# A change to a kernel

A Trainium2 kernel in raw Bass. Each change is traced through the code before it is run; then its result is given, and at the end why.

## The inputs

From the reference program:

~~~python
D_MODEL = 1024
BATCH = 1
SEQ = 512
DEPTH = 1
CHUNK = 64
Q_BLOCK = 128
HEAD_DIM = 64
H_FOX = 8
H_CHK = 8
W_FOX = H_FOX * HEAD_DIM
W_CHK = H_CHK * HEAD_DIM
LEFT_CHUNKS = 8
MAX_REL = 128
N_REL = 2 * MAX_REL + 1
N_BRANCH = 2
D_FF = 4 * D_MODEL
EPS = 1e-6
NEG = -1e30
N_IN = 3 * W_FOX + H_FOX + 3 * W_CHK + N_BRANCH * D_MODEL
SPLITS = tuple(np.cumsum([W_FOX, W_FOX, W_FOX, H_FOX, W_CHK, W_CHK, W_CHK]).tolist())
DEPTH_2 = 2
N_EVEN = (DEPTH_2 + 1) // 2
N_ODD = DEPTH_2 // 2
DN_ALPHA = (2.0 * DEPTH_2) ** 0.25
DN_BETA = (8.0 * DEPTH_2) ** -0.25
LN_EPS = 1e-5
RMS_EPS = 1e-6
GLA_HEADS = 4
GLA_DK = 64
GLA_DV = 128
GLA_GATE_RANK = 16
GLA_TAU = 16.0
GLA_QK = GLA_HEADS * GLA_DK
GLA_V = GLA_HEADS * GLA_DV
GLA_SPLITS = (GLA_QK, GLA_QK, GLA_V, GLA_V, GLA_GATE_RANK)
GLA_IN = sum(GLA_SPLITS)
GLA_OFFSETS = tuple(int(o) for o in np.cumsum(GLA_SPLITS)[:-1])
RW_HEADS = 8
RW_N = 64
RW_W = RW_HEADS * RW_N
RW_DECAY_RANK = 64
RW_A_RANK = 64
RW_GATE_RANK = 160
def setup_inputs(seed=0):
    out = dict(first_inputs(seed))
    for name, value in second_inputs(seed + 1).items():
        if name != "x":
            out[name + "_2"] = value
    return out
def setup_inputs(seed=0):
    import zlib
    import numpy as np
    out = dict(_drawn_inputs(seed))
    spreads = {}
    factors = {'norm1': 7.732,
     'norm2': 3.188,
     'gla_gate_b_2': 7.721,
     'gla_norm_g_2': 8.0,
     'rwkv_w2_2': 2.979,
     'rwkv_a0_2': 8.0,
     'rwkv_k_k_2': 8.0,
     'rwkv_k_a_2': 8.0,
     'rwkv_r_k_2': 3.261,
     'rwkv_ln_g_2': 8.0,
     'rwkv_ln_b_2': 8.0,
     'mla_q_norm_g_2': 8.0,
     'mla_w_q_b_2': 3.131,
     'mla_kv_norm_g_2': 8.0}
    for name, (base, spread) in spreads.items():
        noise = np.random.default_rng([zlib.crc32(name.encode()), seed]).standard_normal(out[name].shape)
        drawn = base * np.exp(spread * noise) if base else spread * noise
        out[name] = __import__('jax').numpy.asarray(drawn.astype(out[name].dtype))
    for name, factor in factors.items():
        out[name] = (out[name] * factor).astype(out[name].dtype)
    return out
~~~

## The kernel

This version passes the check below. Parts that the changes do not touch are left out, as marked.

~~~python
import math
from contextlib import ExitStack
import numpy as np
import concourse.bass as bass
from concourse import mybir
F32 = mybir.dt.float32
F32R = mybir.dt.float32r
BF16 = mybir.dt.bfloat16
I32 = mybir.dt.int32
ACT = mybir.ActivationFunctionType
ALU = mybir.AluOpType
AX = mybir.AxisListType
P = 128
T = 512
D = 1024
KD = D // P
NT = T // P
HD = 64
# ... lines 19 to 22 left out
RNCH = T // RC
# ... lines 24 to 32 left out
    def __init__(self, sem):
        self.sem, self.base = sem, 0
    def at(self, n):
        return self.sem, n + self.base
class Chain:
    def __init__(self, eng, signal, before=0):
        self.eng, self.counter, self.before, self.n = eng, signal, before, 0
    def link(self, instruction):
        self.n += 1
        instruction.then_inc(self.counter.sem, 1)
        self.eng.wait_ge(*self.counter.at(self.n + self.before))
class Core:
    def __init__(self, nc, ctx):
        self.nc, self.ctx, self.counters, self.stage_no, self.named = nc, ctx, {}, 0, 0
    def sb(self, ctx, name, shape, dtype=F32, side="left"):
        return ctx.enter_context(self.nc.sbuf_tensor(f"{name}_{self.stage_no}", shape, dtype, side=side))
    def alias(self, name, shape, dtype, at):
        return self.nc.alloc_sbuf_tensor_at(f"{name}_{self.stage_no}", shape, dtype, offset=at)
# ... lines 51 to 71 left out
def constants(core, A):
    nc, ctx = core.nc, core.ctx
    core.x = core.sb(ctx, "x", [P, KD, T])
    core.ident = core.sb(ctx, "ident", [P, P])
    core.ones = core.sb(ctx, "ones", [P, 32])
    core.mean_ones = core.sb(ctx, "mean_ones", [P, P])
    core.head_ones = core.sb(ctx, "head_ones", [P, P])
    core.centre = core.sb(ctx, "centre", [P, P])
    core.head_ident = core.sb(ctx, "head_ident", [P, HD])
    core.chunk_mask = core.sb(ctx, "chunk_mask", [P, P], BF16)
    core.tri = core.sb(ctx, "tri", [P, 2, P])
    core.in_chunk = core.sb(ctx, "in_chunk", [P, CPT, HD])
    core.scan_keep = core.sb(ctx, "scan_keep", [P, T])
    core.pick_pair_head = core.sb(ctx, "pick_pair_head", [P, 4, P])
    core.of_own_half = core.sb(ctx, "of_own_half", [P, HD])
# ... lines 87 to 97 left out
    places, at = [], 0
# ... lines 99 to 104 left out
    core.places, core.row_tiles = places, -(-at // P)
    core.vec = core.sb(ctx, "vec", [P, core.row_tiles * P])
    core.v = {name: core.vec[:, at:at + n] for name, _, at, n in places}
# ... lines 108 to 143 left out
    core.AH = core.sb(ctx, "act_hi", [P, KD, T], F32R)
    core.AL = core.sb(ctx, "act_lo", [P, KD, T], F32R)
class Span:
    def __init__(self, signal, n):
        self.sem, self.before = signal.sem, signal.base
        signal.base += n
    def at(self, n):
        return self.sem, n + self.before
class Load:
    def __init__(self, n, kt, pieces, width, room):
        self.n, self.kt, self.pieces, self.width, self.room = n, kt, pieces, width, room
class Part:
    def __init__(self, weights, g, n, load):
        self.weights, self.g, self.n, self.load = weights, g, n, load
        assert n <= KD * P
# ... lines 159 to 162 left out
class PairPart(Part):
    def __init__(self, weights, g, n, pair, which):
        super().__init__(weights, g, n, pair.loads[which in "cd"])
        self.pair, self.which = pair, which
    def raw_there(self):
        w, i = self.weights, self.pair.i
        first, second = (w.landed_at(load) for load in self.pair.loads)
# ... lines 170 to 176 left out
    def __init__(self, weights, i, loads):
        self.weights, self.i, self.loads = weights, i, loads
# ... lines 179 to 182 left out
    def __init__(self, core, ctx):
        self.parts, self.loads, self.pairs = [], [], 0
        self.arrivals, self.issued, self.singles, self.users = [0] * (self.LOADS + 1), 0, 0, {}
        self.raw = [core.sb(ctx, f"w32_{n}", [P, KD * P]) for n in range(self.LOADS)]
        self.landed = [core.sig(f"w_landed{n}") for n in range(self.LOADS + 1)]
        self.hi, self.lo, self.used = core.sig("w_hi_ready"), core.sig("w_lo_ready"), core.sig("w_used")
        self.sums, self.made = core.sig("w_sums"), core.sig("seven_made")
        self.kept, self.added = core.sig("seven_kept"), core.sig("seven_added")
# ... lines 191 to 195 left out
        load.before, self.users[room] = self.users.get(room), load
        self.loads.append(load)
        return load
    def add(self, kt, tiles, pieces, width=P):
# ... lines 200 to 237 left out
        for k0, kt, at, width, src in load.pieces:
# ... lines 239 to 251 left out
    def __init__(self, weights, name, tiles, kt, pieces, group=1):
        self.name, self.tiles, self.kt, self.group = name, tiles, kt, group
        self.parts = [weights.add(kt, min(group, tiles - u), pieces(u)) for u in range(0, tiles, group)]
    def bind(self, operand, ready, epilogue):
        self.operand, self.ready, self.epilogue = operand, ready, epilogue
# ... lines 257 to 264 left out
        (w_hi, w_lo), at = g.split_of(self.part(s.u)), (s.u % self.group * self.kt + k) * P
# ... lines 266 to 268 left out
    def __init__(self, weights, name, tiles, kt, pieces):
        self.name, self.tiles, self.kt, self.group = name, tiles, kt, 1
        self.pairs = [weights.add_pair(kt, pieces(u), pieces(u + 1)) for u in range(0, tiles, 2)]
        self.parts = [part for pair in self.pairs for part in pair.parts]
# ... lines 273 to 281 left out
    def __init__(self, weights, name, kt, pieces, together=1):
        self.name, self.tiles, self.kt, self.group, self.together = name, NT, kt, NT, together
        self.parts = [weights.add(2, 1, pieces(k), T) for k in range(0, kt, 2)]
# ... lines 285 to 299 left out
    def __init__(self, job, u, cols, group=1):
        self.job, self.u, self.cols, self.group = job, u, cols, group
        self.pair = job.pairs[u // 2] if isinstance(job, SevenJob) else None
        self.starts = [job.starts(u, k) if cols.start == 0 else None for k in range(job.kt)]
        self.ends = [job.ends(u, k) if cols.stop == T else None for k in range(job.kt)]
class Gemm:
    BANKS, FEW = 6, 2
    def __init__(self, core, ctx, jobs, norms=(), first_parts=9, slots=5, few_banks=None, bank=None, given=0, few_first=None,
                 pair=None, ahead=None, home=None):
        self.core, self.ctx, self.weights, self.jobs, self.early = core, ctx, core.weights, jobs, first_parts
# ... lines 310 to 315 left out
        self.first, self.end = jobs[0].parts[0].g, jobs[-1].parts[-1].g + 1
# ... lines 317 to 338 left out
        self.bank = bank or [core.ps(ctx, f"acc{r}", [P, T]) for r in range(self.BANKS)]
        few, before = False, {}
# ... lines 341 to 423 left out
        for at, src in part.sources():
# ... lines 425 to 430 left out
        for at, src in part.sources():
            last = e.tensor_tensor(w_lo[:, at], src, w_hi[:, at].bitcast(F32), ALU.subtract)
        last.then_inc(w.lo.sem, 1)
    def multiply(self, e, group, between):
        w = self.weights
        kt = group[0].job.kt
        for k in range(kt):
            between(group[0].n + len(group) * k / kt, group[0].n + len(group) * (k + 1) / kt)
            for s in group:
                j, part = s.job, s.starts[k]
                if k == 0 and s.before:
                    e.wait_ge(*s.before())
# ... lines 443 to 445 left out
                first, second, third = j.factors(self, s, k)
# ... lines 447 to 559 left out
class SevenProducts(Hook):
    def __init__(self, core, g, jobs, norm, high_at, low_at, sums_at, made_at, extra, extra_free, splits, free=None,
                 high_free=None):
        self.core, self.g, self.w, self.norm, self.splits, self.free = core, g, core.weights, norm, splits, free
# ... lines 564 to 583 left out
    def gpsimd(self, e):
        core, half, w = self.core, T // 2, self.w
# ... lines 586 to 605 left out
        before = None
        s2, s1, s3, s4 = (self.S[:, n * T:(n + 1) * T] for n in range(4))
        for s in self.subs:
            pair, i = s.pair, s.pair.i
            (a11, a12), (a21, a22) = pair.blocks()
            if before:
                e.wait_ge(*w.sums.at(4 * i))
                e.wait_ge(*w.lo.at(before.parts[1].g + 1))
# ... lines 614 to 620 left out
            if before:
                e.wait_ge(*w.lo.at(before.parts[2].g + 1))
# ... lines 623 to 625 left out
            before = pair
# ... lines 627 to 633 left out
    def multiply(self, e, s, between):
# ... lines 635 to 637 left out
        first, second = slice(0, half), slice(half, T)
# ... lines 639 to 672 left out
        product(p3, c, 1, plain(1, second)).then_inc(w.used.sem, 1)
# ... lines 674 to 679 left out
    def scalar_pair(self, e, s):
        w, i, g = self.w, s.pair.i, self.g
        e.wait_ge(*w.made.at(3 * i + 1))
        if i:
            e.wait_ge(*w.added.at(5 * i - 4))
# ... lines 685 to 689 left out
        for k, after in enumerate(self.splits):
# ... lines 691 to 695 left out
    def vector_pair(self, e, s):
# ... lines 697 to 703 left out
        if i:
            e.wait_ge(*w.added.at(5 * i))
# ... lines 706 to 709 left out
        e.tensor_tensor(z[:, 0:3:2, :], p2_p6, spread(self.kept[:, :], 2), ALU.add).then_inc(w.added.sem, 1)
# ... lines 711 to 714 left out
        e.wait_ge(*w.added.at(5 * i + 1))
        e.tensor_tensor(z[:, 3:5, :], p5_p7, spread(z[:, 2, :], 2), ALU.add).then_inc(w.added.sem, 1)
        e.wait_ge(*w.added.at(5 * i + 2))
        e.tensor_tensor(p5, p5, z[:, 4, :], ALU.add).then_inc(w.added.sem, 1)
        e.wait_ge(*w.used.at(c.g + 1))
        e.tensor_tensor(z[:, 1, :], p3, z[:, 3, :], ALU.add).then_inc(w.added.sem, 1)
# ... lines 721 to 724 left out
        e.tensor_tensor(p4, p4, z[:, 4, :], ALU.add).then_inc(w.added.sem, 1)
    def before_of(self, s):
        at = self.subs.index(s)
        return [self.subs[at - 1]] if at else []
    def vector_after(self, e, n):
        for k, after in enumerate(self.splits):
# ... lines 731 to 742 left out
    def __init__(self, dst, func=None, scale=1.0):
        self.dst, self.func, self.scale = dst, func or ACT.Copy, scale
# ... lines 745 to 761 left out
    def __init__(self, dst, share, shift, first=0, order=(0,)):
        self.dst, self.share, self.shift, self.shifted, self.order = dst, share, shift, shift.shifted, order
        self.rest = shift.rest[:, first:first + share.shape[1]]
# ... lines 765 to 777 left out
    def __init__(self, core, ctx, shares, shifted):
        self.shares, self.shifted = shares, shifted
        self.rest = core.sb(ctx, "shift_rest", [P, sum(share.shape[1] for share in shares)])
        self.made = Span(core.sig("shift_made"), 1 + len(shares))
# ... lines 782 to 793 left out
    def __init__(self, core, alpha=1.0, x_ready=always):
        self.x, self.alpha, self.x_ready = core.x, alpha, x_ready
# ... lines 796 to 805 left out
    def __init__(self, r, y, high, low):
        self.r, self.y, self.high, self.low = r, y, high, low
# ... lines 808 to 827 left out
    def __init__(self, gate, y, high, low):
        self.gate, self.y, self.high, self.low = gate, y, high, low
# ... lines 830 to 861 left out
    def __init__(self, core, pairs, *tiles):
        super().__init__(*tiles)
        self.placed = Span(core.sig("seven_low"), pairs)
# ... lines 865 to 886 left out
class GatedSum(Epilogue):
    DVE_STEPS, ACT_TAKES = (0, 2), (0, 1)
    def __init__(self, gates, y, high, low, gates_ready):
        self.gates, self.y, self.high, self.low, self.gates_ready = gates, y, high, low, gates_ready
# ... lines 891 to 896 left out
    def vector(self, e, g, s):
        i = s.u // 2
        first, second, y = self.gates[:, i, :], self.gates[:, i + KD, :], self.y[:, i % 2, :]
# ... lines 900 to 906 left out
        e.tensor_tensor(y, second, s.acc, ALU.mult).then_inc(g.made.sem, 1)
# ... lines 908 to 913 left out
    def __init__(self, core, src, high, low, after=(-1,) * KD):
        self.src, self.high, self.low, self.after = src, high, low, after
        self.hi, self.lo = Span(core.sig("lead_hi"), len(after)), Span(core.sig("lead_lo"), len(after))
        self.free = [None] * len(after)
    def scalar_after(self, e, n):
        for k, after in enumerate(self.after):
# ... lines 920 to 922 left out
        for k, after in enumerate(self.after):
# ... lines 924 to 932 left out
    def __init__(self, core, tile, func, after):
        self.tile, self.func, self.after = tile, func, after
        self.done = Span(core.sig("through"), len(after))
    def scalar_after(self, e, n):
        for k, after in enumerate(self.after):
# ... lines 938 to 942 left out
    def __init__(self, k, cols, h, after, before):
        self.k, self.cols, self.h, self.after, self.before = k, cols, h, after, before
class Norm(Hook):
    RING, LATE_SQUARES = T * 4, False
    def __init__(self, core, src, n, squares, high=None, low=None, in_place=True, g=None, b=None, eps=0.0, features=D,
                 spans=HALVES, level=(-1, -1), root=(0, 0), scale=(-1, -1), ready=None, readers=(), lane=0, free=None, free_bank=None):
        self.core, self.src, self.n, self.high, self.low, self.in_place = core, src, n, high, low, in_place
        self.g, self.b, self.eps, self.features, self.spans, self.ready = g, b, eps, features, spans, ready
# ... lines 951 to 959 left out
        self.added = Span(core.sig("norm_added"), H * self.early)
        self.rooted, self.spread = Span(core.sig("norm_rooted"), H), Span(core.sig("norm_spread"), H)
        self.scaled = Span(core.sig("norm_scaled"), H * n)
        split, odd = high is not None, n // 2
# ... lines 964 to 984 left out
        bank, at = (self.core.stat_bank[h], T // 2) if self.H == 2 else (self.core.stat_bank[1], 0)
# ... lines 986 to 1029 left out
    def level(self, e, h):
        e.wait_ge(*self.summed.at(self.last_of[h] + 1))
        sums, level, at = self.sums_of(h), self.stat_of(h, 0), h * self.quarter
        if self.early:
            e.tensor_scalar(level, self.early_sums()[:, at:at + self.quarter], self.eps * self.features, None,
                            ALU.add).then_inc(self.added.sem, 1)
            e.wait_ge(*self.added.at(h + 1))
# ... lines 1037 to 1069 left out
    def scalar_after(self, e, n):
        for h in range(self.H):
            for q in self.squares:
                if q.after == n and (q.h == h if self.LATE_SQUARES else h == 0):
                    ready = self.square_ready(q)
                    if ready:
                        e.wait_ge(*ready)
# ... lines 1077 to 1096 left out
class LayerNorm(Norm):
    LATE_SQUARES = True
    def __init__(self, core, mean=(0, 0), centre=(-1, -1), **kinds):
        n = KD
        super().__init__(core, lambda k: core.x[:, k, :], n, **kinds)
        self.mean_before, self.centre_after = mean, centre
        self.totals = [EDGE - 1 + EDGE - 1, EDGE - 1 + 2 * (EDGE - 1)]
        self.totalled, self.placed = Span(core.sig("norm_total"), self.totals[1]), Span(core.sig("norm_placed"), 2 * n)
        self.meant, self.centred = Span(core.sig("norm_mean"), 2), Span(core.sig("norm_centred"), 2 * n)
    def gpsimd(self, e):
        total = self.core.norm_total
        for k in range(1, EDGE):
            e.wait_ge(*self.ready(k, 1))
# ... lines 1110 to 1113 left out
        for h, span in enumerate(HALVES):
            for i in range(EDGE - 1):
                e.wait_ge(*self.ready(EDGE + i, h))
# ... lines 1117 to 1144 left out
    def tensor(self, e, a, b):
        for h, span in enumerate(HALVES):
            if a <= self.mean_before[h] < b:
# ... lines 1148 to 1150 left out
                e.wait_ge(*self.ready(self.n - 1, h))
# ... lines 1152 to 1166 left out
def norm_space(core, ctx, layer_norms=True, at=None, bank=None):
# ... lines 1168 to 1173 left out
    core.norm_squares = buffer("norm_squares", [P, Norm.RING])
    core.norm_stat = buffer("norm_stat", [P, 2, 3, P])
    if layer_norms:
        core.norm_total = buffer("norm_total", [P, T])
    else:
        core.norm_y = buffer("norm_y", [P, 4, T // 2])
    core.stat_bank = bank or [core.ps(ctx, f"norm_bank{n}", [P, T]) for n in range(2)]
def tile_of(x, at=0):
    return lambda k: x[:, at + k, :]
def operand_of(high, low, at=0):
    return lambda s, k: (high[:, at + k, :], low[:, at + k, :])
def behind(core, gemm, name, before, **kinds):
    tail = gemm.edges[name, "tail"]
    head = gemm.edges.get((name, "head"), len(gemm.subs))
# ... lines 1188 to 1192 left out
def rms_between(core, g, name, before, g_vec, in_place):
    tail, head, a, b, kinds = behind(core, g, name, before, g=g_vec, in_place=in_place, eps=1e-6)
    squares = [Square(k, WHOLE, 0, tail - EDGE + k, tail - EDGE + (k | 3) + 1.5) for k in range(EDGE)]
    for h, first in enumerate((tail, tail + EDGE)):
# ... lines 1197 to 1200 left out
def ln_between(core, g, name, before, layer, half):
    tail, head, a, b, kinds = behind(core, g, name, before, g=core.v[f"ln_g{layer}{half}"],
# ... lines 1203 to 1205 left out
    return LayerNorm(core, squares=squares, mean=(a + 1.5, head + 0.5), centre=(a, b), level=(a + 1, b),
                     root=(a + 4.25, head + 3.25), scale=([(b - 1, 0, 4), (b, 4, KD)], b), **kinds)
WINDOW = 2 * P
class Start(Hook):
    EARLY, LATE = (0, 1), (2, 3)
    def __init__(self, core, ctx, A, x_tok_at, scratch_at, bank):
        self.core, self.source, self.bank = core, A["x"][0].rearrange("(t p) d -> t p d", p=P), bank
# ... lines 1213 to 1237 left out
        core, weights = self.core, self.core.weights
# ... lines 1239 to 1259 left out
    def tensor(self, e, a, b):
# ... lines 1261 to 1276 left out
        if a <= 3 < b:
            e.wait_ge(*self.kept_x.at(2 * NT))
            e.wait_ge(*self.loaded_rows.at(16 * len(self.core.places)))
# ... lines 1280 to 1284 left out
    def turn(self, e, t):
        e.wait_ge(*self.loaded_x[t].at(16))
        if t == 0:
            e.wait_ge(*self.kept_g.at(1))
        if t == self.LATE[1]:
            e.wait_ge(*self.kept_x.at(2 * t))
        for half in range(2):
            for k in range(4):
                last = e.transpose(self.raw_banks(t)[half][:, k * P:(k + 1) * P],
                                   self.x_tok[:, t, (4 * half + k) * P:(4 * half + k + 1) * P], self.core.ident[:, :])
        last.then_inc(self.turned_x.sem, 1)
# ... lines 1296 to 1355 left out
            e.wait_ge(*self.squared.at(t))
        e.activation(self.junk[:, :], self.x_tok[:, t, :], ACT.Square, accum_out=self.sums[:, t:t + 1]).then_inc(self.squared.sem, 1)
        e.wait_ge(*self.squared.at(t + 1))
        e.activation(self.root[:, t:t + 1], self.sums[:, t:t + 1], ACT.Sqrt, scale=1.0 / D, bias=self.eps[:, 0:1])\
         .then_inc(self.rooted.sem, 1)
class PairAttention(Hook):
# ... lines 1362 to 1376 stand in the diff
        units = ("scored", "maxed", "exped", "inverted", "scaled", "turned_p", "ready_p")
        self.scored, self.maxed, self.exped, self.inverted, self.scaled, self.turned_p, self.ready_p = (
            Span(core.sig(f"a_{s}"), self.UNITS) for s in units)
        self.multiplied = Span(core.sig("a_multiplied"), sum(len(self.groups(r)) for r in range(self.PAIRS)))
        self.kept = Span(core.sig("a_kept"), self.PAIRS)
        self.steps = range(self.UNITS + self.OUT + 1)
        self.far_units = 0
        self.seen = Span(core.sig("a_far_seen"), sum(self.added(head, keys).shape[1] < keys
                                                     for head, _, keys in map(self.unit, range(self.UNITS))))
    def steps_in(self, a, b):
        return [m for m in self.steps if a <= self.places[m] < b]
    @staticmethod
    def unit(n):
        return n // 8 * 2 + n % 2, n // 2 % 4, (n // 2 % 4 + 1) * P
# ... lines 1391 to 1402 stand in the diff
    def turn(self, e, n):
        i = self.unit(n)[1]
        e.wait_ge(*self.scaled.at(n + 1))
        if n >= 2:
            e.wait_ge(*self.ready_p.at(n - 1))
        for kt in range(i + 1):
            last = e.transpose(self.turned[n % 2][:, kt * P:(kt + 1) * P], self.probs[n % self.RING][:, kt * P:(kt + 1) * P],
                               self.core.ident[:, :])
        last.then_inc(self.turned_p.sem, 1)
    def kept_blocks(self, n):
        head, i, keys = self.unit(n)
        return self.blocks[:, i + 1, 0:i + 1, :] if head % 2 else self.blocks[:, 0:i + 1, i, :]
    def read_blocks(self, j, kt, first, last):
        return self.blocks[:, first + 1:last + 2, kt, :] if j else self.blocks[:, kt, first:last + 1, :]
    def groups(self, r):
        return self.LAST_GROUPS if self.split and r == self.PAIRS - 1 else self.GROUPS
# ... lines 1419 to 1421 left out
    def multiply(self, e, n):
# ... lines 1423 to 1429 left out
        elif group[0] == 0 and self.before:
            e.wait_ge(*self.before.kept.at(self.before.PAIRS - 1 + r))
        for kt in range(i + 1):
            first = max(kt, group[0])
            for j in range(2):
                last = e.matmul(self.o_bank[r % 2][HD * j:HD * j + HD, first * P:(i + 1) * P], self.values(kt, 2 * r + j),
                                self.read_blocks(j, kt, first, i), start=(kt == 0), stop=(kt == i))
# ... lines 1437 to 1449 stand in the diff
        for m in self.steps_in(a, b):
            if m < self.UNITS:
                e.wait_ge(*self.scored.at(m + 1))
                if m >= 4:
                    e.wait_ge(*self.exped.at(m - 3))
                self.least(e, m)
            if 0 <= m - self.SCALE < self.UNITS:
                self.scale(e, m - self.SCALE)
            r = self.pair_ending(m, self.OUT)
            if r is not None:
                if self.split and r in self.split.DIRECT:
                    self.split.low_of_bank(e, r, self.o_bank[r % 2])
# ... lines 1462 to 1464 left out
            if self.split:
                self.split.vector_step(e, m)
    def least(self, e, m):
        head, _, keys = self.unit(m)
        added, at = self.added(head, keys), m % 4
        score, start = self.score[m % 2], LARGEST
        first = keys - added.shape[1]
# ... lines 1472 to 1476 left out
        e.tensor_tensor_reduce(out=score[:, first:keys], in0=score[:, first:keys], in1=added, scale=1.0, scalar=start,
                               op0=ALU.add, op1=ALU.min, accum_out=self.neg_max[:, at:at + 1]).then_inc(self.maxed.sem, 1)
    def scale(self, e, n):
        keys, inverse = self.unit(n)[2], self.inverse[:, n % 4:n % 4 + 1]
# ... lines 1481 to 1483 left out
        e.tensor_scalar(self.probs[n % self.RING][:, 0:keys], self.probs[n % self.RING][:, 0:keys], inverse, None, ALU.mult)\
         .then_inc(self.scaled.sem, 1)
    def keep_turned(self, e, n):
# ... lines 1487 to 1490 left out
        elif self.before:
            e.wait_ge(*self.before.products_done(self.before.PAIRS - 1, i))
        turned = self.turned[n % 2][:, 0:(i + 1) * P].rearrange("p (c q) -> p c q", q=P)
        e.activation(self.kept_blocks(n), turned, ACT.Copy).then_inc(self.ready_p.sem, 1)
    def scalar(self, e, a, b):
        for m in self.steps_in(a, b):
            n = m - self.TURN
            late = 0 < n < self.UNITS and n % 8 == 0
            if 0 <= n < self.UNITS and not late:
                self.keep_turned(e, n)
            if m < self.UNITS:
                keys = self.unit(m)[2]
                e.wait_ge(*self.maxed.at(m + 1))
                if m >= self.RING:
                    e.wait_ge(*self.turned_p.at(m - self.RING + 1))
                e.activation(self.probs[m % self.RING][:, 0:keys], self.score[m % 2][:, 0:keys], ACT.Exp, scale=-1.0,
                             bias=self.neg_max[:, m % 4:m % 4 + 1],
                             accum_out=self.sums[:, m % 4:m % 4 + 1]).then_inc(self.exped.sem, 1)
            if late:
                self.keep_turned(e, n)
            if self.split:
                r = self.pair_ending(m, self.OUT)
                if r in self.split.DIRECT:
# ... lines 1514 to 1522 stand in the diff
    core.pair_attention_space = ([tile[:, n, :] for tile in probs for n in range(tile.shape[1])], probs_T,
                                 core.sb(ctx, "far_min", [P, 4]), core.sb(ctx, "neg_max", [P, 4]), core.sb(ctx, "exp_sums", [P, 4]),
                                 core.sb(ctx, "inverse_sums", [P, 4]))
class WideMask(Hook):
    def __init__(self, core, ctx):
        self.core, self.tile = core, core.sb(ctx, "wide_mask", [P, T], BF16)
        self.made = Span(core.sig("wide_mask"), 2)
# ... lines 1530 to 1535 left out
class MixSplit:
    DIRECT = (6, 7)
    def __init__(self, core, src, high, low, steps, free):
        self.src, self.high, self.low, self.steps, self.free = src, high, low, steps, free
        self.hi, self.lo = Span(core.sig("split_hi"), KD), Span(core.sig("split_lo"), KD)
# ... lines 1541 to 1557 left out
    def ready(self, e, s, k):
        if s.u == 0:
            e.wait_ge(*self.lo.at(k + 1))
class Forget(Hook):
    def __init__(self, core, ctx, fa, scratch_at, forget_bias, qs, ks):
        H = 8
        self.H, self.core, self.fa, self.qs, self.ks, self.forget_bias = H, core, fa, qs, ks, forget_bias
        self.bias = core.sb(ctx, "forget_bias", [H, 1])
        self.z, self.mag, self.soft, self.log_f, self.cum, self.one = (
            core.alias(s, [H, T], F32, scratch_at + n * T * 4)
            for n, s in enumerate(("f_z", "f_abs", "f_soft", "f_log", "f_cum", "f_one")))
        self.loaded, self.row = Span(core.sig("f_loaded"), 16), Span(core.sig("f_row"), 16)
        self.steps = Span(core.sig("f_dve"), 5)
        self.exps, self.ones = Span(core.sig("f_act"), 2), Span(core.sig("f_ones"), 1)
# ... lines 1572 to 1601 left out
    def gpsimd_first(self, e):
        e.dma_start(self.bias[:, :], self.forget_bias[0].rearrange("(h o) -> h o", o=1)).then_inc(self.loaded.sem, 16)
        e.memset(self.qs[HD:HD + 1, :, :], -1.0).then_inc(self.ones.sem, 1)
# ... lines 1605 to 1610 left out
    def __init__(self, core, ctx, rel_bias, scratch, near, window, extended_at):
        H = 8
        self.H, self.core, self.rel_bias, self.scratch, self.near, self.window = H, core, rel_bias, scratch, near, window
        self.ext = core.alias("rel_extended", [H, EXTENDED], F32, extended_at)
        self.far = core.sb(ctx, "rel_far", [P, H])
        self.loaded, self.extended = Span(core.sig("rel_loaded"), 16), Span(core.sig("rel_extended"), 1)
        self.stored, self.windows = Span(core.sig("rel_stored"), 16), Span(core.sig("rel_windows"), 32)
        self.made = Span(core.sig("rel_made"), 2)
# ... lines 1619 to 1640 left out
class Rope(Hook):
    STEPS = 12
    def __init__(self, core, ctx, A, scratch_at, first):
        self.core, self.first, self.tiles = core, first, []
        self.positions, self.freq = A["positions_2"], A["rope_freq"]
        self.pos = core.alias("rope_pos", [P, T], I32, scratch_at)
        self.turns, self.over, self.angle, self.shifted = (
            core.alias(f"rope_{s}", [P, T], F32, scratch_at + (n + 1) * T * 4)
            for n, s in enumerate(("turns", "over", "angle", "shifted")))
        self.cosine, self.sine = (core.sb(ctx, f"rope_{s}", [P, T]) for s in ("cos", "sin"))
        self.rate, self.sign = core.sb(ctx, "rope_rate", [P, 1]), core.sb(ctx, "rope_sign", [P, 1])
        self.parity = core.alias("rope_parity", [P, HD], F32, scratch_at + 5 * T * 4)
        self.loaded, self.marked = Span(core.sig("rope_loaded"), 32), Span(core.sig("rope_marked"), 2)
        self.made, self.table = Span(core.sig("rope_made"), self.STEPS + 1), Span(core.sig("rope_table"), 2)
# ... lines 1655 to 1676 left out
    def turn(self, e, n):
        x, swapped, _, _, _, _, (swaps, turned, _) = self.tiles[n]
        e.wait_ge(*self.table.at(2))
        e.wait_ge(*swaps.at(32))
        quarters = [slice(t * P, (t + 1) * P) for t in range(NT)]
        for q in quarters:
            e.tensor_tensor(swapped[:, q], swapped[:, q], self.sine[:, q], ALU.mult).then_inc(turned.sem, 1)
            e.tensor_tensor(x[:, q], x[:, q], self.cosine[:, q], ALU.mult).then_inc(turned.sem, 1)
        e.wait_ge(*turned.at(2 * NT))
        for q in quarters:
            e.tensor_tensor(x[:, q], x[:, q], swapped[:, q], ALU.add).then_inc(turned.sem, 1)
# ... lines 1688 to 1695 left out
    def gpsimd(self, e):
        self.place(e, 0)
        self.swap(e, 1)
        x, places, placed = self.again
# ... lines 1700 to 1757 left out
    def __init__(self, rope, free):
        self.rope, self.free = rope, free
# ... lines 1760 to 1763 left out
    def __init__(self, rope):
        self.rope = rope
    def gpsimd(self, e):
        self.rope.swap(e, 0)
class Results:
    def __init__(self, signal, names):
        self.counter, self.names = signal, list(names)
        self.index = {name: n + 1 for n, name in enumerate(self.names)}
        assert len(self.index) == len(self.names)
        self.marked = 0
# ... lines 1774 to 1779 left out
    def before(self, it):
        return self.counter.at(it * len(self.names))
class Named(Span):
    def __init__(self, signal, names):
        super().__init__(signal, len(names))
        self.index, self.marked = {name: n + 1 for n, name in enumerate(names)}, 0
# ... lines 1786 to 1792 left out
class Gla(Hook):
    STEP, SPACING = 9.0, 2.5
    def __init__(self, core, ctx, A, first, at, tiles, bank):
# ... lines 1796 to 1798 left out
        hid_at, tmp_at, o_at, late_at = at
# ... lines 1800 to 1829 left out
    def ready(self, free, norm, low_rank, keys, values, gates):
# ... lines 1831 to 1876 left out
    def scores(self, e, t):
        cols = slice(t * P, (t + 1) * P)
        if t >= 2:
            e.wait_ge(*self.dve.of(f"outb{t - 2}"))
        elif t:
            e.wait_ge(*self.dve.of(f"ATb{t - 1}"))
        for p in range(2):
            for j in range(2):
                rows = slice(HD * j, HD * j + HD)
                last = e.matmul(self.bank[j][:, p * P:(p + 1) * P], self.z[rows, p, cols], self.up[rows, p, cols],
                                start=True, stop=True)
        self.pe.mark(last, f"A{t}")
# ... lines 1889 to 2262 left out
def rwkv_chunks_stage(core, rw, decay, rate, gate, o, o_at, G, F, spare, at):
# ... lines 2264 to 2272 left out
    pe_names = in_order((1, ["MT0", "MT1", "BONUS"]), (0, ["V", "TA", "TB"] + both("BA") + both("KAa")), (1, both("T2")),
# ... lines 2274 to 2276 left out
                        second=low_of(2, 3))
# ... lines 2278 to 2284 left out
    act_names = in_order((0, ["V", "TA", "TB"]), (1, both("T2")), (0, ["TK", "TV", "Z"]), (2, ["sq"]), (1, both("T4")), (0, both("AV")),
                         (2, ["Ew", "En", "Ex"]), (1, both("T8")), (0, ["LG"] + both("P")), (2, ["root"]),
                         (0, each("F") + ["Y"]),
                         second=["sig13", "sig14"] + low_of(2, 3))
# ... lines 2289 to 2299 left out
    with ExitStack() as c:
# ... lines 2301 to 2321 left out
        second = core.first_pair
# ... lines 2323 to 2359 left out
        def _(e):
# ... lines 2361 to 2366 left out
            def keys(p):
# ... lines 2368 to 2407 left out
        def _(e):
# ... lines 2409 to 2447 left out
            def turn(src):
                def emit(b):
                    for t in range(NT):
                        last = e.transpose(b[:, t * P:(t + 1) * P], src[:, t * P:(t + 1) * P], core.ident[:, :])
                    return last
                return emit
# ... lines 2454 to 2516 left out
            def lower_left(p):
                def emit(b):
                    for t in range(NT):
                        for j in J:
                            for half in range(2):
                                first, second = quarter(half, 0), quarter(half, 1)
# ... lines 2523 to 2526 left out
            def join(p):
                def emit(b):
                    for t in range(NT):
                        for j in J:
                            for half in range(2):
                                first, second = quarter(half, 0), quarter(half, 1)
# ... lines 2533 to 2546 left out
            def keys(p):
# ... lines 2548 to 2551 left out
            def values(p):
# ... lines 2553 to 2564 left out
            def queries(p):
# ... lines 2566 to 2572 left out
            def head(tok):
# ... lines 2574 to 2630 left out
        def _(e):
# ... lines 2632 to 2655 left out
            def keys(p):
# ... lines 2657 to 2667 left out
            def queries(p):
# ... lines 2669 to 2788 left out
        def _(e):
# ... lines 2790 to 2842 left out
            def keys(p):
# ... lines 2844 to 2846 left out
            def values(p):
# ... lines 2848 to 2894 left out
class States(Hook):
# ... lines 2896 to 2898 left out
    def __init__(self, core, o, y, q, G, S, gate, squares, stat, early, bank):
# ... lines 2900 to 2902 left out
        places = [(self.step_at(n), 0, f"S{n}") for n in range(1, RNCH)]
# ... lines 2904 to 2931 left out
    def x_ready(self, e, s, k):
        e.wait_ge(*self.added.at(s.u + 1))
# ... lines 2934 to 3096 left out
    def gpsimd(self, e):
        J = self.core.jobs["mix0a"]
        for u in range(KD):
            x = self.core.x[:, u, :]
            e.wait_ge(*self.g.act_of(self.g.last_sub(J, u)))
            e.tensor_tensor(x, x, self.early(u), ALU.add).then_inc(self.added.sem, 1)
class Early(Keep):
    def __init__(self, states, alpha):
        super().__init__(states.early, scale=1.0 / alpha)
# ... lines 3106 to 3109 left out
def plan(core, A):
    w, jobs = core.weights, core.jobs
    w_in, fox = A["w_in"][0], 3 * 4 * P
    chk, gate = fox + 8, fox + 8 + 3 * 4 * P
# ... lines 3114 to 3123 left out
    for name, first in (("fox", 0), ("chk", chk)):
        add(f"{name}_q", 4, KD, columns(w_in, first, KD))
        add(f"{name}_k", 4, KD, columns(w_in, first + T, KD))
        jobs[f"{name}_v"] = TokenJob(w, f"{name}_v", KD, wide_columns(w_in, first + 2 * T), NT if name == "fox" else 2)
# ... lines 3128 to 3183 left out
def first_attentions(core, ctx, A, scratch, o, o_at, wide, wide_at):
    J, nc = core.jobs, core.nc
    values_at = nc.sbuf_base
    chk_v, chk_at = core.sb(ctx, "chk_v", [P, NT, T]), nc.sbuf_base
    chk_q, chk_k = (core.sb(ctx, f"chk_{s}", [P, 4, T]) for s in "qk")
# ... lines 3189 to 3195 stand in the diff
    window = core.alias("rel_window", [P, 8, WINDOW], F32, o_at + 4 * T * 4)
    bank = [core.ps(ctx, f"bank{n}", [P, T]) for n in range(8)]
    start = Start(core, ctx, A, wide_at + 8 * T * 4, o_at, bank)
    forget = Forget(core, ctx, fa, chk_at, A["forget_bias"], qs, ks)
    relative = Relative(core, ctx, A["rel_bias"], scratch, near, window, values_at)
# ... lines 3201 to 3206 left out
    keep_all("fox", KeepHeads(lambda head: qs[:, head, :], scale=-HD ** -0.5), KeepHeads(lambda head: ks[:, head, :]),
             Keep(tile_of(fox_v)))
    keep_all("chk", Keep(tile_of(chk_q), scale=-HD ** -0.5), Keep(tile_of(chk_k)), Keep(tile_of(chk_v)))
    J["gates"].bind(operand_of(core.AH, core.AL), normed, Keep(tile_of(wide)))
    names = ["fa"] + [f"{name}_{part}" for name in ("fox", "chk") for part in "qkv"] + ["gates"]
    g = Gemm(core, ctx, [J[name] for name in names], first_parts=0, given=1, slots=4, few_banks=J["chk_q"], bank=bank, ahead=core.ahead)
    start.gemm = g
    forget.place(g, g.last_sub(J["fa"], 0).n)
    def head_rows(tensor):
        return lambda head: tensor[HD * (head % 2):HD * (head % 2) + HD, head // 2, :]
    def values_of(v):
        return lambda kt, head: v[:, kt, HD * head:HD * head + HD]
# ... lines 3219 to 3224 left out
    def chk_ready(e, n):
        if n == 0:
            e.wait_ge(*g.act_of(g.last_sub(J["chk_v"], NT - 1)))
    def causal(head, keys):
        return core.causal_mask[:, T - keys:T]
# ... lines 3230 to 3239 stand in the diff
def mix_and_ffn(core, ctx, A, o, o_at, wide, wide_at):
    J, nc = core.jobs, core.nc
    bank = [core.ps(ctx, f"bank{n}", [P, T]) for n in range(8)]
    norm_space(core, ctx, False, o_at, bank[6:8])
    hid_at = nc.sbuf_base
# ... lines 3245 to 3248 left out
    lead = Lead(core, tile_of(o), tile_of(hid_hi), tile_of(hid_lo), [k // 2 - 1 for k in range(KD)])
    sigmoids = Through(core, tile_of(wide), ACT.Sigmoid, [-1] * 3 + [0] * 3 + [1] * 3 + [2] * 3)
# ... lines 3251 to 3253 left out
    def hidden_ready(up):
        def ready(e, s, k):
            if s.n == g.start_of(s.job):
                e.wait_ge(*g.dve_of(g.last_sub(up, k)))
        return ready
# ... lines 3259 to 3261 left out
    J["last_gates"].bind(act, always, Keep(tile_of(wide, 12), ACT.Sigmoid))
    J["branch"].bind(lambda s, k: (hid_hi[:, 4 * (s.u % 2) + k, :], hid_lo[:, 4 * (s.u % 2) + k, :]), branch_ready,
                     GatedSum(wide, y, tile_of(core.AH), tile_of(core.AL), sigmoids.wait))
    J["mix"].bind(act, mixed_ready, Residual(core))
    for c in range(4):
        J[f"up{c}"].bind(act, lambda e, s, k: norm2.wait(e, s, k), ReluSquared(r, y, tile_of(hid_hi), tile_of(hid_lo)))
# ... lines 3268 to 3274 left out
    J["glr"].bind(act, normed, Keep(tile_of(wide, 15)))
    J["gla_qk"].bind(act, normed, Keep(tile_of(wide, 8)))
    J["gla_v"].bind(act, always, Keep(tile_of(v)))
    J["gla_gate"].bind(act, always, Keep(tile_of(gate)))
    J["rw"].bind(act, always, KeepShifted(tile_of(wide), core.v["mu"], shift, order=RW_ORDER))
    J["rw_tail"].bind(act, always, KeepShifted(tile_of(wide, 14), core.v["mu_tail"], shift, 14))
# ... lines 3281 to 3288 left out
    gla = Gla(core, ctx, A, g.start_of(J["gla_v"]), (hid_at, tmp_at, o_at + 4 * T * 4, wide_at + 12 * T * 4),
              (tile_of(wide, 8), tile_of(wide, 10), wide[:, 15, :], v, gate, o), bank[2:8])
    gla.ready(g.dve_of(g.last_sub(J["branch"], 2 * KD - 1)), final, there("glr", 0), there("gla_qk", 3), there("gla_v", NT - 1), there("gla_gate", NT - 1))
    core.first_pair = FirstPair(core, ctx, A, wide, hid_at, wide_at + 15 * T * 4, gate_at + T * 4, gla.last_at, g.start_of(J["rw"]), gla, bank[2:8])
# ... lines 3293 to 3295 left out
class SwigluFfn:
# ... lines 3297 to 3321 left out
    def hidden_ready(self, up):
        def ready(e, s, k):
# ... lines 3324 to 3333 left out
def even_out_to_end(core, ctx, A, o, o_at, out):
# ... lines 3335 to 3342 left out
    qs, ks = (core.alias(f"mla_{s}", [P, 2, 4, T], F32, hid_at + n * KD * size) for n, s in enumerate("qk"))
# ... lines 3344 to 3373 left out
    for name, epilogue in (("kv", Keep(tile_of(o, 6))), ("k_pe", Keep(lambda u: k_pe)), ("q", Keep(tile_of(o)))):
# ... lines 3375 to 3378 left out
    for quad in range(4):
        J[f"kn{quad}"].bind(operand_of(kv_hi, kv_lo), always, KeepHeads(lambda h, quad=quad: ks[:, quad % 2, h, :]))
        J[f"qr{quad}"].bind(act, q_normed, Keep(lambda u, quad=quad: qr[:, quad % 2, :]))
        J[f"qn{quad}"].bind(act, always, KeepHeads(lambda h, quad=quad: qs[:, quad % 2, h, :], scale=scale))
    names = ffn.names + ["kv", "k_pe", "q"]
    names += ["v0", "kn0", "qr0", "qn0", "v1", "qr1", "kn1", "qn1", "qr2", "kn2", "qn2", "qr3", "kn3", "qn3"]
    split = MixSplit(core, tile_of(o), tile_of(core.AH), tile_of(core.AL), SPLIT_STEPS, core.weights.used.at(J["qn3"].parts[-1].g + 1))
    J["mix1"].bind(act, split.ready, Residual(core, DN_ALPHA, x_placed))
# ... lines 3387 to 3391 left out
    head, v0 = g.edges["kv", "head"], g.start_of(J["v0"])
    kv_norm = Norm(core, tile_of(o, 6), 2, [Square(k, WHOLE, 0, head + 4 + k, head + 7) for k in range(2)],
                   tile_of(kv_hi), tile_of(kv_lo), g=core.v["kv_g"], eps=1e-6, features=MLA_KV, spans=(WHOLE,),
                   level=(head + 6,), root=(head + 9,), scale=(head + 8,), readers=(v0,),
                   ready=lambda k, h: J["kv"].epilogue.there(g, g.sub_of(J["kv"], k, 1)))
    there = [g.last_sub(J["q"], k).n for k in range(6)]
    q_norm = Norm(core, tile_of(o), 6, [Square(k, WHOLE, 0, there[k], there[min(k | 3, 5)] + 1.5) for k in range(6)],
                  tile_of(core.AH), tile_of(core.AL), g=core.v["q_g"], eps=1e-6, features=MLA_Q, spans=(WHOLE,),
                  level=(v0 - 1,), root=(v0 + 3,), scale=(v0 + 2,), readers=(g.start_of(J["qr0"]),), lane=1,
                  free=kv_norm.summed.at(2), free_bank=kv_norm.inverted.at(1),
                  ready=lambda k, h: J["q"].epilogue.there(g, g.sub_of(J["q"], k, 1)))
# ... lines 3403 to 3407 left out
    even_seven = SevenProducts(core, g, [J["up01"], J["up02"]], ffn.first_norm, core.wide_at, o_at, norm_at, norm_at + 8 * KD * P,
# ... lines 3409 to 3413 left out
    for quad in range(4):
        sub = g.last_sub(J[f"qr{quad}"], 0)
        rope.add(qr[:, quad % 2, :], swapped[:, quad % 2, :], g.act_of(sub), None if quad else sub.n + 1,
                 [(slice(32 * h, 32 * h + 32), qs[HD:HD + ROPE, quad % 2, h, :]) for h in range(4)])
    def ready(e, n):
        if n % 8 == 0:
            e.wait_ge(*g.act_of(g.last_sub(J[f"qn{n // 16}"], n // 8 % 2)))
        if n % 16 == 0:
# ... lines 3422 to 3424 left out
            elif n == 16:
                rope.wait_again(e)
            rope.wait(e, n // 16 + 1)
    def causal(head, keys):
        return wide_mask.tile[:, T - keys:T]
    def of_quad(tensor):
        return lambda head: tensor[0:HD + ROPE, head // 4 % 2, head % 4, :]
    places = []
    for quad in range(4):
        span = [(g.last_sub(J[f"qn{quad}"], 1).n, 4.1)] if quad else []
        if quad < 3:
            rotary, keys, plain = (g.start_of(J[f"{s}{quad + 1}"]) for s in ("qr", "kn", "qn"))
            span += [(rotary, 4.1), (keys, 1.4), (keys + 1, 1.4), (plain, 4.1)]
            places += places_over(span, 16, 2.0)
# ... lines 3439 to 3445 stand in the diff
                              (norm_at + 14 * KD * P, tmp_at + size), [g.dve_of(g.last_sub(J["up10"], 11))], splits)
    g.late = range(g.start_of(J["v1"]), g.start_of(J["mix1"]))
    g.run(wide_mask, states, RopeLoad(rope, states.dve.of("lo3")), ffn.first_norm, even_seven, ffn.second_norm, kv_norm, RopeFirst(rope), q_norm, rope, mla,
          odd.first_norm, odd_seven, end)
    core.stage_no += 1
SPLIT_STEPS = (51, 52, 53, 54, 55, 57)
LAST_PLACES = [0.5, 0.7, 0.9] + [1.03 + 0.11 * n for n in range(13)]
def places_over(span, n, behind):
    total, found = sum(t for _, t in span) - behind, []
    for i in range(n):
        left = behind + (i + 0.5) / n * total
        for sub, t in span:
            if left < t:
                found.append(sub + left / t)
                break
# ... lines 3461 to 3464 left out
    def __init__(self, token_end, half):
        self.token_end, self.half = token_end, half
# ... lines 3467 to 3473 left out
class TokenEnd(Hook):
# ... lines 3475 to 3487 left out
    def place(self, g, bank, before, beside, last, rows_free):
        self.g, self.bank, self.before, self.rows_free = g, bank, before, rows_free
# ... lines 3490 to 3497 left out
    def tensor(self, e, a, b):
        for n in range(2 * NT):
            if a <= self.turn_at + n < b:
                t, half = divmod(n, 2)
                if n == 0:
                    e.wait_ge(*self.g.dve_of(self.g.last_sub(self.before, KD - 1)))
# ... lines 3504 to 3579 left out
def transformer_program(nc, A, out):
    with ExitStack() as ctx:
# ... lines 3582 to 3586 left out
        o, o_at = core.sb(ctx, "o", [P, KD, T]), nc.sbuf_base - KD * T * 4
# ... lines 3588 to 3605 left out
~~~

## The check

Each version is built for the chip and then run in the instruction-level simulator with its race detector on. The run must end, and the outputs must be finite and agree with the reference within bounds. A version can fail by a data race, a semaphore race, a deadlock, NaN or inf, wrong values, a read of memory that it has not written, or a refusal by the build. The simulator fills memory that was never written with NaN and refuses most reads of bytes that still belong to an earlier tile. The race detector takes semaphore waits and drains, with what follows from them, as order. Queue order serves between TensorE's matmuls and transposes, except in the row-tile case below; on another engine it does not order a compute instruction's write after an earlier compute instruction's read, whatever the distance. It also counts as data races, when nothing orders them, two engines on one PSUM bank and 32-partition quadrant, reads included; two matmuls from different row tiles of one tiling mode into one bank and quadrant; and two Pool instructions in which different Q7 cores both read or both write the same 16 partitions, the cores being counted from each operand's start partition. A wait on an engine's compute instruction covers its earlier compute instructions. Most reads of SBUF or PSUM bytes last written under another tensor's name are refused, padding included.

## Change 1, to the kernel above

~~~diff
--- before.py
+++ after.py
@@ -1362,15 +1362,14 @@
     SCALE = 1
     GROUPS = ((0, 1, 2, 3),)
     LAST_GROUPS = ((0, 1, 2), (3,))
-    def __init__(self, core, bank, places, queries, keys, values, out, added, ready, before=None, apart=False, turn=2,
-                 split=None):
+    TURN, VALUES, OUT, RING = 4, 5, 6, 4
+    def __init__(self, core, bank, places, queries, keys, values, out, added, ready, before=None, split=None):
         self.core, self.UNITS = core, len(places)
         self.PAIRS = self.UNITS // 8
-        self.TURN, self.VALUES, self.OUT, self.RING = turn, turn + 1, turn + 2, turn + 1
         last, step = places[-1], places[-1] - places[-2]
         self.places = list(places) + [last + step * (n + 1) for n in range(self.OUT + 1)]
         self.queries, self.keys, self.values, self.out, self.added, self.ready = queries, keys, values, out, added, ready
-        self.before, self.apart, self.split = before, apart, split
+        self.before, self.split = before, split
         self.score, self.turned, self.o_bank = bank[0:2], bank[2:4], bank[4:6]
         self.probs, self.probs_T, self.far, self.neg_max, self.sums, self.inverse = core.pair_attention_space
         self.blocks = self.probs_T[:, :, :].rearrange("p r (c q) -> p r c q", q=P)
@@ -1391,12 +1390,12 @@
     def pair_ending(self, m, late):
         r, rest = divmod(m - late - 7, 8)
         return r if rest == 0 and 0 <= r < self.PAIRS else None
-    def scores(self, e, n, units):
-        for m in range(n, n + units):
+    def scores(self, e, n):
+        for m in (n, n + 1):
             self.ready(e, m)
             if m >= 2:
                 e.wait_ge(*self.exped.at(m - 1))
-        for m in range(n, n + units):
+        for m in (n, n + 1):
             head, i, keys = self.unit(m)
             e.matmul(self.score[m % 2][:, 0:keys], self.queries(head)[:, P * i:P * i + P], self.keys(head)[:, 0:keys],
                      start=True, stop=True).then_inc(self.scored.sem, 1)
@@ -1437,13 +1436,11 @@
         last.then_inc(self.multiplied.sem, 1)
     def tensor(self, e, a, b):
         for m in self.steps_in(a, b):
-            if m < self.UNITS:
-                if not self.apart:
-                    self.scores(e, m, 1)
-                elif m % 2 == 0:
-                    self.scores(e, m, 2)
-            if 0 <= m - self.TURN < self.UNITS:
+            if m % 2 == 0 and m < self.UNITS:
+                self.scores(e, m)
+            if m % 2 == 0 and 0 <= m - self.TURN < self.UNITS:
                 self.turn(e, m - self.TURN)
+                self.turn(e, m - self.TURN + 1)
             if 0 <= m - self.VALUES < self.UNITS:
                 self.multiply(e, m - self.VALUES)
     def vector(self, e, a, b):
@@ -1514,9 +1511,9 @@
                     e.wait_ge(*self.products_done(r, 3))
                     self.split.high_of_bank(e, r, self.o_bank[r % 2])
                 self.split.scalar_step(e, m)
-def pair_attention_space(core, ctx, at=None):
+def pair_attention_space(core, ctx, at=None, last_at=None):
     if at is None:
-        probs, probs_T = [core.sb(ctx, "probs", [P, 3, T])], core.sb(ctx, "probs_T", [P, NT + 1, T])
+        probs, probs_T = [core.sb(ctx, "probs", [P, 3, T]), core.alias("probs_last", [P, 1, T], F32, last_at)], core.sb(ctx, "probs_T", [P, NT + 1, T])
     else:
         probs = [core.alias(f"probs{n}", [P, 2, T], F32, at_n) for n, at_n in enumerate(at[0:2])]
         probs_T = core.alias("probs_T", [P, NT + 1, T], F32, at[2])
@@ -3189,7 +3186,7 @@
     fox_v, ahead_at = core.sb(ctx, "fox_v", [P, NT, T]), nc.sbuf_base - NT * T * 4
     near = core.sb(ctx, "near", [P, 8, WINDOW])
     core.ahead = tuple(core.alias(f"ahead_{s}", [P, KD * P], F32R, ahead_at + n * KD * P * 4) for n, s in enumerate(("hi", "lo")))
-    pair_attention_space(core, ctx)
+    pair_attention_space(core, ctx, last_at=o_at + 7 * T * 4)
     core.causal_mask = core.sb(ctx, "causal_mask", [P, T], BF16)
     qs, ks = (core.alias(f"fox_{s}", [P, 8, T], F32, wide_at + n * 8 * T * 4) for n, s in enumerate("qk"))
     fa = core.alias("fa", [P, T], F32, chk_at + 8 * T * 4)
@@ -3230,10 +3227,10 @@
     def near_bias(head, keys):
         return near[:, head, WINDOW - min(keys, WINDOW):WINDOW]
     first, second = g.start_of(J["chk_q"]), g.start_of(J["gates"])
-    fox = PairAttention(core, bank[2:8], [first + 0.25 + 0.315 * n for n in range(32)], lambda head: qs[0:HD + 1, head, :],
+    fox = PairAttention(core, bank[2:8], [first + 0.25 + 0.3 * n for n in range(32)], lambda head: qs[0:HD + 1, head, :],
                     lambda head: ks[0:HD + 1, head, :], values_of(fox_v), tile_of(o), causal, fox_ready)
-    chk = PairAttention(core, bank[2:8], [second + 0.25 + 0.315 * n for n in range(32)], head_rows(chk_q), head_rows(chk_k), values_of(chk_v),
-                    tile_of(o, 4), near_bias, chk_ready, fox, apart=True)
+    chk = PairAttention(core, bank[2:8], [second + 0.25 + 0.3 * n for n in range(32)], head_rows(chk_q), head_rows(chk_k), values_of(chk_v),
+                    tile_of(o, 4), near_bias, chk_ready, fox)
     g.late = range(first, len(g.subs) - 1)
     g.run(start, relative, forget, fox, chk)
     core.stage_no += 1
@@ -3439,7 +3436,7 @@
         else:
             places += [span[0][0] + place for place in LAST_PLACES]
     mla = PairAttention(core, bank[2:8], places, of_quad(qs), of_quad(ks),
-                        lambda kt, head: v[:, kt, HD * head:HD * head + HD], tile_of(o), causal, ready, turn=3, split=split)
+                        lambda kt, head: v[:, kt, HD * head:HD * head + HD], tile_of(o), causal, ready, split=split)
     split.attention = mla
     splits = [g.start_of(J["down10"]) + 2 + k for k in range(4)]
     odd_seven = SevenProducts(core, g, [J["up11"]], odd.first_norm, core.wide_at, o_at, norm_at, norm_at + 8 * KD * P,
~~~

### Trace

1. The diff, hunk by hunk.
 - Constructor: `TURN, VALUES, OUT, RING = 4, 5, 6, 4` becomes a class constant. Fox and chk had 2, 3, 4, 3 and mla had 3, 4, 5, 4. `turn` and `apart` go.
 - `scores`: always takes units n and n+1.
 - `tensor`: scores and two transposes on even steps, values on every step.
 - `pair_attention_space`: a fourth probability slot, `probs_last`, an alias at `last_at`.
 - First attentions: `last_at=o_at + 7 * T * 4`.
 - Places: spacing 0.315 becomes 0.3; `apart=True` goes.
 - mla: `turn=3` goes.

2. Slots. `[tile[:, n, :] for tile in probs for n in range(tile.shape[1])]` gives 3 + 1 = 4 tiles, so `n % self.RING` with 4 is in range. The `at` branch has 2 + 2 = 4. `probs_last` is [128, 1, 512] F32, 2048 bytes per partition; `o` spans 8 * 2048 bytes, so tile 7 ends exactly at its end. No new space is taken.

3. Tensor order, first trips. Step 0 scores units 0 and 1 into `score[0]` and `score[1]`. Step 2 waits `exped.at(1)` and `exped.at(2)`, both met by scalar steps 0 and 1. Step 4 scores 4 and 5, then turns 0 and 1 without a `ready_p` wait. `scaled.at(2)` comes from vector step 2, since scale runs one step behind. Nothing in the first trips looks forward.

4. Can the doubled turn block? At even m, `turn(m-3)` waits `scaled.at(m-2)`, from vector step m-2, and `ready_p.at(m-4)`, which is unit m-5, kept at scalar step m-1. That keep waits for unit m-5's transpose, made at tensor step m-2. Scalar exp m-1 waits `turned_p.at(m-4)`, again unit m-5 from step m-2. For even m, exp m needs unit m-4, turned in tensor step m itself, but the scores there need only exps up to m-1. No cycle appears.

5. The late keep, n = 8, scalar step 12. Exp 12 comes first and needs unit 8 turned, at tensor step 12. Keep 8 may wait on pair 0's last product: unit 7, `VALUES` = 5, also tensor step 12, after the turns. Those turns are 8 and 9; turn 9 waits `ready_p.at(8)`, unit 7, kept at scalar step 11. Multiply 7 follows. Keep 8 can then run, so the cycle stays open.

6. Four-slot statistics. `neg_max[m % 4]` is rewritten after `exped.at(m-3)`, which is unit m-4. `sums[m % 4]` is rewritten by exp m after unit m-4 was turned, hence scaled, hence its inverse was taken. For the inverse slot n % 4, the printed scale of n-4 precedes turn n-4, exp n and then the scaling of n. The exact wait in the scaling is among lines left out, but the ring of 4 fits four columns.

7. Probability reuse. Exp m overwrites slot m % 4 after `turned_p.at(m-3)`, the completion of unit m-4's transposes. Unit 31 of fox uses slot 3; chk unit 3 writes it again. The chk counters are new, and m < RING skips the wait for units 0 to 3. Are the fox transposes of 28 to 31 covered? Scalar itself waits `turned_p` in fox's `keep_turned` (the exact line is left out), and the printed activation copies those banks. Fox's final step on 0.3 spacing is 38, at 11.65 subs, before chk's 12.25 if chk_q, chk_k and chk_v fill twelve subs. Scalar order puts the chk exps after those keeps, and the waits carry the order.

8. PSUM. `score` is bank[2:4], `turned` bank[4:6] and `o_bank` bank[6:8]. Turns n and n+1 go to different banks, each after `ready_p.at(n-1)` for its own bank. For chk, heads in a pair start at partitions 0 and 64, so they are different row tiles. The Trainium skill's PSUM page calls two row tiles writing one bank a collision. Unit parity and head parity agree in `unit`, so units m and m+1 always hold different score banks, and a bank sees one row position throughout an attention.

9. `probs_last` against `o`. Chk pair r writes `tile_of(o, 4)`, so pair 3 writes tile 7, whose bytes held slot 3. That evacuation needs the products of unit 31, which need `ready_p` of 31, hence its transposes, the last readers of slot 3. The write covers all 512 columns under the name `o` before later reads of `o`. The reuse closes at the end of chk.

10. `probs_last` against `rel_window`. The window starts at `o_at + 4 * T * 4` and takes 8 * 256 * 4 = 8192 bytes, so its heads 6 and 7 lie in the same 2048 bytes. Fox exp 3 now writes into those bytes. Formerly the first writes there came in chk, after `near` was used. Does anything order the window's readers before fox exp 3? Exp 3 waits `maxed.at(4)`, a vector instruction, so a reader on VectorE placed earlier in the program is covered. A reader on Pool would need a wait inside `fox_ready` or forget. Relative's body and `fox_ready` are left out; no line printed makes it a race, and this stays the riskiest access.

11. mla end. `OUT` goes 5 to 6, and pair r ends at step 8r + 13. Pairs 0 to 5 end by step 53; `SPLIT_STEPS` finishes at 57, with k = 4 (step 45) at 55 and k = 5 (step 53) at 57. Pair 7's product for unit 63 is tensor step 68, at last_sub + 1.03 + 0.11 * 17 = 2.90. Its evacuation is step 69, at 3.01, formerly 2.90.

12. Could 3.01 lock mix1? `split.ready` makes TensorE wait `lo.at(8)` at k = 7 of its first group. If that group is two subs, its window ends at 3, and the product at 2.90 is still emitted in time. Whether vector emits step 69 before the Residual epilogue depends on the run loop, which is left out. The suspicion remains open but unproven.

13. Weighing. The handshakes printed run without a cycle, the four rings match the four slots, and tile 7 is released by unit 31's transposes before pair 3's evacuation. Two points rest on unseen lines: the window overlap (a race) and step 69 at 3.01 (a deadlock). Neither follows from a printed line. The forecast is a narrow pass; the riskiest new access is fox exp 3 into `probs_last`, closed on the printed lines only by `e.wait_ge(*self.maxed.at(m + 1))` if the window's reader is an earlier vector instruction.

Verdict before the run: it passes the check (chance of passing: 56 in 100).

### Result

The version deadlocked.

~~~text
DeadlockException: Deadlock detected!
simulate(): machine quiescent with 19 timeline(s) still parked — deadlock:
  Core 0: DVE waits for PE, PE waits for DVE.
  Core 0: DVE is stuck at I-22903 (EventSemaphore, just before kernel.py:802): w_used (Sem106) is 284 and must be >= 285. PE I-17022 (Matmult, kernel.py:449) would add 1, but comes 2 instructions after I-17020, where PE is stuck; 91 more instructions would add to it.
  Core 0: PE is stuck at I-17020 (Matmult, kernel.py:447): split_lo (Sem205) is 7 and must be >= 8. DVE I-22912 (TensorTensor, kernel.py:15
~~~

## Trying a fix

Step 12 suspected this fault: DVE wants `w_used` 285, likely in Residual, while PE wants `split_lo` 8, pair 7's low half at step 69. `OUT` 6 moved that from 2.90 to 3.01. `LAST_PLACES` must bring step 69 below 3; the message is cut after I-22912.

~~~diff
--- before.py
+++ after.py
@@ -3447,5 +3447,5 @@
     core.stage_no += 1
 SPLIT_STEPS = (51, 52, 53, 54, 55, 57)
-LAST_PLACES = [0.5, 0.7, 0.9] + [1.03 + 0.11 * n for n in range(13)]
+LAST_PLACES = [0.5, 0.7, 0.9] + [1.03 + 0.103 * n for n in range(13)]
 def places_over(span, n, behind):
     total, found = sum(t for _, t in span) - behind, []
~~~

Step 69 now lands at 1.03 + 0.103 * 18 = 2.884, below the 2.90 that passed, and unit 63's product at 2.781, inside the k = 7 window before its wait. Step 51 stays at 1.03 and no count or space changes. The risk is a handshake moved slightly earlier, such as unit 56 at 1.545 instead of 1.58, or a race that the deadlock hid; both look small. Chance of passing: 84 in 100.

The patched version passed the check.

The run confirms that closer places in `LAST_PLACES` end this deadlock; the patched version was not run on a chip. It cures the fault by order of emission, with no added wait, and gives up the 0.11 spacing of the last thirteen units. The bound "below 3" and the k = 7 window of the forecast rest on the left-out run loop. The table is no "must": the tail `last + step * (n + 1)` is another place.

## Why change 1 failed

The rule is one of emission order. `steps_in` takes a step when `a <= self.places[m] < b`, and `low_of_bank` releases `split.ready` only if DVE meets it before the epilogue of the group that waits for it. The rule comes from the code and the message; that the window ends at 3 stays likely, since the run loop is left out. Before the change, `turn=3` gave `mla` an `OUT` of 5, which put pair 7's evacuation at step 68, at 2.90.

The Trainium skill's PSUM page gives VectorE a strict FIFO and TensorE's matmuls in program order, so a chip would hang too (not run).

The trace in hindsight. Step 12 reached the place: "Could 3.01 lock mix1?" It then left the suspicion "open but unproven", and step 13 forecast a pass, setting it level with the window overlap. What was not pursued is the boundary. If the first group is two subs, as step 12 supposed, its k = 7 slice in `multiply` runs from 2.75 to 3. The product at 2.90 falls in it, but `low_of_bank` falls in the next window, after the group that needs it. An emitted product was therefore not enough.

Step 10's overlap of `probs_last` with `rel_window` also stands in the patched version, so the check found no race there.

To carry over. When a software-pipeline depth such as `OUT` grows, recompute the places of the steps whose results a product group waits for, and check that each engine still meets such a step before its own wait on that group.
